# Two-layer trunk: short convolution, attention and retrieved-expert feed-forward over token chunks

A Trainium2 kernel in raw Bass, and a series of changes to it. Each change is traced through the code, then its result is given.

The kernel runs four phases, one for each pair of layer and 128-token chunk, and each phase has 16 groups of eight expert slots. For a group, GPSIMD gathers rows of peer_u and peer_v into u_ring and v_ring, the vector engine forms the dot products, the scalar engine applies Gelu and the gates and builds diagonal matrices, and the tensor engine adds the weighted rows into acc in PSUM, save four slots of the last group, which the vector engine adds. Convolution, attention, projections and routing are cut into steps, listed in PE_START, START and SIDE, which the engines work through before and between the groups. Each tensor-engine result of a step is a numbered PSUM tile: tile_filled counts tiles in tensor-engine order, and one tile_emptied semaphore per bank counts how many of its tiles have been read out. Further semaphores such as dot_done, act_done, diag_made and v_added order the group pipeline.

## The inputs

The reference program's inputs, by name, type and shape:

~~~text
x: float32 [1, 256, 1024]
mem: float32 [1, 256, 1024]
g_mix: float32 [2, 1024]
w_in_a: float32 [1, 1024, 2560]
conv_w: float32 [1, 3, 768]
w_in_b: float32 [1, 1024, 1024]
w_out: float32 [2, 1024, 1024]
g_mem: float32 [2, 1024]
w_mem_kv: float32 [2, 1024, 512]
g_kv: float32 [1024]
w_kv: float32 [1024, 1548]
b_f: float32 [12]
g_ffn: float32 [2, 1024]
peer_wq: float32 [2, 1024, 2048]
peer_keys: float32 [2, 8, 2, 128, 128]
peer_u: float32 [2, 16384, 1024]
peer_v: float32 [2, 16384, 1024]
g_final: float32 [1024]
~~~

## The kernel

This version passes the check below. Parts that the changes do not touch are left out, as marked.

~~~python
from contextlib import ExitStack
import concourse.bass as bass
from concourse import mybir
ALU = mybir.AluOpType
ACT = mybir.ActivationFunctionType
AX = mybir.AxisListType
F32 = mybir.dt.float32
U32 = mybir.dt.uint32
P = 128
D = 1024
KD = D // P
T = 256
NCH = T // P
DH = 64
CONV = 768
NB = CONV // P
NF = CONV // DH
CONV_K = 3
PC = 256
NPAIR = D // P
HEADS = 8
TOPK = 16
NKEY = 128
EPS = 1e-6
SCALE = DH ** -0.5
LOW = -3.0e38
G = 8
GROUPS = HEADS * TOPK // G
PHASES = 4
NT = 4
NT_START = 6
NW = 5
NI = 4
WARM_UP = 15
PE_LAST = G // 2
def attention_pairs(ph):
    return list(range(NB, NPAIR)) if ph < 2 else list(range(NPAIR))
def make_schedule():
    def attn(ph, *ks):
        return [("attn", ph, k) for k in ks]
    def out(ph, *cols):
        return [("out", ph, i) for i in cols]
    def conv(c, *parts):
        return [("in", c, int(p[1]), p[0]) for p in parts]
    def rms(*step):
        return ("rms", step)
    chunk0 = [*conv(0, "b0"), ("mem_k", 0), *conv(0, "u1"), ("in_q",), ("mem_v", 0), *attn(0, 0), *conv(0, "c1"),
              *attn(0, 1), *conv(0, "b1"), *attn(0, 2), *conv(0, "u2"), *attn(0, 3), *conv(0, "c2"), ("keys", 0),
              *conv(0, "b2"), *out(0, 0, 1, 2, 3)]
    chunk1 = [*conv(1, "b0", "u1", "c1"), *attn(1, 0), *conv(1, "b1"), *attn(1, 1), *conv(1, "u2"), *attn(1, 2, 3)]
    pe_start = [("consts",), rms("xnorm", 0), ("xnorm", 0), *conv(0, "u0"), rms("xnorm", 1), ("xnorm", 1),
                *conv(1, "u0"), rms("mem_rows", 0, 0), ("mem_rows", 0, 0),
                *conv(0, "c0"), rms("mem_rows", 0, 1), ("mem_rows", 0, 1), *chunk0, *conv(1, "c0"),
                rms("ffn", 0), ("ffn", 0), ("route", 0, 0), *chunk1]
    start = [("consts",), rms("xnorm", 0), ("xnorm", 0), rms("xnorm", 1), ("xnorm", 1), rms("mem_rows", 0, 0),
             *conv(0, "u0"), ("mem_rows", 0, 0), rms("mem_rows", 0, 1), *conv(1, "u0"), ("mem_rows", 0, 1),
             *conv(0, "c0"), *chunk0, rms("ffn", 0), ("ffn", 0), *conv(1, "c0"), ("route", 0, 0),
             *chunk1]
    side = {(ph, g): [] for ph in range(PHASES) for g in range(GROUPS)}
    side[0, 0] += [*conv(1, "c2", "b2"), ("route", 0, 1), *out(1, 0, 1)]
    side[0, 1] += [*out(1, 2, 3), rms("ffn", 1)]
    side[0, 2] += [("ffn", 1)]
    side[0, 5] += [("mem_rows", 1, 0)]
    side[0, 7] += [("mem_rows", 1, 1)]
    for h in range(2, HEADS):
        side[0, 2 * h - 3] += [("route", 0, h)]
    for h in range(HEADS):
        side[0, (2, 4, 6, 8, 10, 12, 13, 14)[h]] += [("route", 1, h)]
    side[0, 4] += [rms("mem_rows", 1, 0)]
    side[0, 6] += [rms("mem_rows", 1, 1)]
    side[0, 8] += [("mem_k", 1)]
    side[0, 10] += [("mem_v", 1)]
    side[0, 14] += [("keys", 1)]
    for ph in (2, 3):
        c = ph - 2
        mix = {g: side[ph - 1, g] for g in range(GROUPS)}
        mix[0] += [rms("norm", c)]
        mix[1] += [("norm", c), ("k", c, 0), ("k", c, 1), ("k", c, 2)]
        mix[2] += [("v", c, 0), ("v", c, 1), ("v", c, 2), ("forget", c)]
        mix[3] += [("qf", c, 0), ("qf", c, 1), ("qf", c, 2), ("qf", c, 3)]
        mix[4] += attn(ph, 0, 1, 2)
        mix[5] += attn(ph, 3, 4)
        mix[6] += attn(ph, 5, 6)
        mix[7] += attn(ph, 7, 8)
        mix[8] += attn(ph, 9) + out(ph, 0, 1, 2, 3) + [rms("ffn", ph)]
        mix[9] += [("ffn", ph)]
    for h in range(7):
        side[1, 9 + h] += [("route", 2, h)]
        side[2, 9 + h] += [("route", 3, h)]
    side[2, 0] += [("route", 2, 7)]
    side[3, 0] += [("route", 3, 7), ("final", 0)]
    return pe_start, start, side
PE_START, START, SIDE = make_schedule()
assert sorted(map(str, PE_START)) == sorted(map(str, START))
def step_tiles(step):
    kind = step[0]
    if kind == "consts":
        return [("gains",)]
    if kind == "xnorm":
        return [("xT", step[1], i) for i in range(2)]
    if kind == "keys":
        return [("key", step[1], i) for i in range(4)]
    if kind == "in":
        return [(step[3], *step[1:3])]
    if kind == "in_q":
        return [("qm",)]
    if kind == "mem_rows":
        return [("mT", *step[1:], i) for i in range(2)]
    if kind in ("mem_k", "mem_v"):
        return [("m" + kind[-1], step[1])]
    if kind == "norm":
        return [("nT", step[1], i) for i in range(2)]
    if kind in ("k", "v", "qf", "out"):
        return [step]
    if kind == "forget":
        return [("f", step[1]), ("cum", step[1])]
    if kind == "attn":
        _, ph, k = step
        n = len(attention_pairs(ph))
        return ([("lg", ph, k)] if k < n else []) + ([("pT", ph, k - 1)] if 1 <= k <= n else []) + \
               ([("y", ph, k - 2)] if k >= 2 else [])
    if kind == "ffn":
        return [("fT", step[1], i) for i in range(2)]
    if kind == "route":
        return [("q", *step[1:]), ("sc", *step[1:])]
    return []
STEPS = PE_START + [s for ph in range(PHASES) for g in range(GROUPS) for s in SIDE[ph, g]]
TILES = [t for s in STEPS for t in step_tiles(s)]
TILE = {t: n for n, t in enumerate(TILES)}
def place_tiles():
    bank, turn, last = {}, {}, [-1] * NT_START
    count = [0] * NT_START
    for n, t in enumerate(TILES):
        open_banks = range(NT_START if n < TILE["fT", 0, 0] else NT)
        b = min(open_banks, key=lambda i: last[i])
        bank[t], turn[t] = b, count[b]
        last[b] = n
        count[b] += 1
    return bank, turn, count
BANK, TURN, USES = place_tiles()
ROUTES = [s[1:] for s in STEPS if s[0] == "route"]
LAST_ROUTE = {ph: [r for r in ROUTES if r[0] == ph][-1] for ph in range(PHASES)}
def piece_of(tile):
    kind = tile[0]
    if kind == "mT":
        return "mem", tile[1]
    if kind == "key":
        return "keys", tile[1]
    if kind == "out":
        return (kind, 0, tile[2]) if tile[1] < 2 else tile
    if kind == "q":
        return (kind, 0, tile[2]) if tile[1] < 2 else tile
    if kind in ("u", "c", "b"):
        return kind, tile[2]
    return tile if kind in ("mk", "mv", "qm", "k", "v", "qf") else None
LAST_USE = {}
for _t in TILES:
    if piece_of(_t):
        LAST_USE[piece_of(_t)] = _t
HELD = [("c", 0), ("b", 0), ("u", 1), ("c", 1), ("b", 1), ("u", 2), ("c", 2), ("b", 2)]
GUEST = ("q", 0, 1)
PIECES = [p for p in LAST_USE if p not in HELD and p != GUEST]
PIECE = {t: n for n, t in enumerate(PIECES)}
for _n in range(NW, len(PIECES)):
    assert TILE[LAST_USE[PIECES[_n - NW]]] < min(TILE[t] for t in TILES if piece_of(t) == PIECES[_n])
def trunk(nc, x, mem, g_mix, w_in_a, conv_w, w_in_b, w_out, g_mem, w_mem_kv, g_kv, w_kv, b_f, g_ffn,
          peer_wq, peer_keys, peer_u, peer_v, g_final, out):
    u_rows = peer_u.rearrange("l n d -> (l n) d")
    v_rows = peer_v.rearrange("l n d -> (l n) d")
    NEXP = peer_u.shape[1]
    def weight_source(key):
# ... lines 172 to 176 left out
        w, col = {
            "mk": lambda: (w_mem_kv[key[1]], 0),
            "mv": lambda: (w_mem_kv[key[1]], PC),
            "u": lambda: (w_in_a[0], PC * key[1]),
            "c": lambda: (w_in_a[0], CONV + PC * key[1]),
            "b": lambda: (w_in_a[0], 2 * CONV + PC * key[1]),
            "qm": lambda: (w_in_a[0], 3 * CONV),
            "k": lambda: (w_kv, PC * key[2]),
            "v": lambda: (w_kv, CONV + PC * key[2]),
            "qf": lambda: (w_in_b[0], PC * key[2]),
            "out": lambda: (w_out[key[1] // 2], PC * key[2]),
            "q": lambda: (peer_wq[key[1] // 2], PC * key[2]),
        }[kind]()
        return w.rearrange("(k p) n -> p k n", p=P)[:, :, col:col + PC]
    with ExitStack() as ctx:
        def sb(name, shape, dt=F32):
            return ctx.enter_context(nc.sbuf_tensor(name, shape, dt))
        def sem(name):
            return ctx.enter_context(nc.semaphore(name))
        u_ring = sb("u_ring", [P, G, D])
        v_ring = sb("v_ring", [P, G, D])
        w_ring = sb("w_ring", [P, NW, KD * PC])
        xres = sb("xres", [P, NCH, D])
        xffn = sb("xffn", [P, 2, D])
        gain_row = sb("gain_row", [P, D])
        xn = sb("xn", [P, D])
        hT = sb("hT", [P, KD, T])
        fT = sb("fT", [P, 2, KD, P])
        yT = sb("yT", [P, KD, T])
        qT = sb("qT", [P, NPAIR, P])
# ... lines 207 to 218 left out
        TAIL = CONV_K - 1
# ... lines 220 to 245 left out
        rest = sb("rest", [P, 2, NKEY])
        cand = sb("cand", [P, 2, TOPK * TOPK])
        best = sb("best", [P, TOPK])
        bestpos = sb("bestpos", [P, TOPK], U32)
        poshl = sb("poshl", [P, 2, TOPK], U32)
        pick = cand[:, :, :].rearrange("p a n -> p (a n)").rearrange("p (a b) -> p a b", b=TOPK)
        picked = sb("picked", [P, 2, TOPK])
        gexp = sb("gexp", [P, TOPK])
        gstat = sb("gstat", [P, 3])
        GM, GMEM, GKV, CW = 0, 2 * KD, 4 * KD, 5 * KD
        NROW = CW + CONV_K * NB
        acc = ctx.enter_context(nc.psum_tensor("acc", [P, D], F32))
        xf = ctx.enter_context(nc.psum_tensor("xf", [P, D], F32))
        banks = [ctx.enter_context(nc.psum_tensor(f"tile{i}", [P, 512], F32)) for i in range(NT)]
        banks += [xf[:, 512 * i:512 * i + 512] for i in range(NT_START - NT)]
        x_landed = [sem(f"x_landed{i}") for i in range(NCH)]
        rows_landed = sem("rows_landed")
        wf_landed = sem("wf_landed")
        gain_row_landed = sem("gain_row_landed")
        w_landed = [sem(f"w_landed{i}") for i in range(NW)]
        held_landed = [sem(f"held_landed{i}") for i in range(len(HELD))]
        guest_landed = sem("guest_landed")
        u_landed = [sem(f"u_landed{i}") for i in range(G)]
        v_landed = [sem(f"v_landed{i}") for i in range(G)]
        consts_made = sem("consts_made")
        idx_copied = sem("idx_copied")
        gather_go = sem("gather_go")
        tile_filled = sem("tile_filled")
        tile_emptied = [sem(f"tile_emptied{i}") for i in range(NT_START)]
        xf_made = sem("xf_made")
        head_filled = sem("head_filled")
        v_added = sem("v_added")
        dot_done = sem("dot_done")
        gelu_done = sem("gelu_done")
        diag_made = sem("diag_made")
        acc_read = sem("acc_read")
        dve_done = sem("dve_done")
        xn_made = sem("xn_made")
        ms_made = sem("ms_made")
        rms_made = sem("rms_made")
        xffn_made = sem("xffn_made")
        max_made = sem("max_made")
        exp_made = sem("exp_made")
        prob_made = sem("prob_made")
        best_made = sem("best_made")
        gexp_made = sem("gexp_made")
        idx_made = [sem(f"idx_made{i}") for i in range(2)]
        gate_made = [sem(f"gate_made{i}") for i in range(2)]
        table_loaded = sem("table_loaded")
        fabs_made = sem("fabs_made")
        fexp_made = sem("fexp_made")
        logf_made = sem("logf_made")
        act_done = sem("act_done")
        y_final = sem("y_final")
        out_stored = sem("out_stored")
        def bank(key):
            return banks[BANK[key]]
        def filled(eng, key):
            eng.wait_ge(tile_filled, TILE[key] + 1)
        def emptied(eng, key):
            eng.wait_ge(tile_emptied[BANK[key]], TURN[key] + 1)
        def empties(ins, key):
            ins.then_inc(tile_emptied[BANK[key]], 1)
        def piece(key):
            if key in HELD:
                n = HELD.index(key)
                ring = (u_ring, v_ring)[n // (G // 2)]
                at = 2 * (n % (G // 2))
                return ring[:, at:at + 2, :].rearrange("p a b -> p (a b)")
            if key == GUEST:
                return kv_buf[:, 0:KD * PC]
            return w_ring[:, PIECE[key] % NW, :]
        def piece_landed(eng, key):
            if key in HELD:
                eng.wait_ge(held_landed[HELD.index(key)], 16)
            elif key == GUEST:
                eng.wait_ge(guest_landed, 16)
            else:
                eng.wait_ge(w_landed[PIECE[key] % NW], 16 * (PIECE[key] // NW + 1))
        def heads_ready(ph, h):
            return HEADS * (ph // 2) + (HEADS if ph == 1 else h + 1)
        def rms_calls():
            n = {}
            for s in STEPS + [("final", 1)]:
                if s[0] == "rms":
                    n[s[1]] = len(n)
                elif s[0] == "final":
                    n[s] = len(n)
            return n
        RMS = rms_calls()
        XN = {}
        for s in STEPS:
            if s[0] == "xnorm":
                XN[s] = ("xT", s[1], 1)
            elif s[0] == "mem_rows":
                XN[s] = ("mT", *s[1:], 1)
            elif s[0] == "norm":
                XN[s] = ("nT", s[1], 1)
        XNPOS = {s: n for n, s in enumerate(XN)}
        PAIRS = [(ph, k) for ph in range(PHASES) for k in range(len(attention_pairs(ph)))]
        PAIR = {p: n for n, p in enumerate(PAIRS)}
        block = ctx.enter_context(nc.Block())
        @block.sync
        def _(sp):
# ... lines 350 to 356 left out
            def load_gain_row(src):
                sp.dma_start(gain_row[:, :], src.partition_broadcast(P)).then_inc(gain_row_landed, 16)
# ... lines 359 to 388 left out
        def _(pool):
# ... lines 390 to 401 left out
            def when(semaphore, value):
                pool.wait_ge(semaphore, value)
                if not isinstance(value, int):
                    pool.sem_inc(gather_go, 1)
            def fetch(rows_, ring, s, column, ph, landed):
                pool.indirect_dma_start(
                    ring[:, s, :], None, rows_[:, :],
                    bass.IndirectOffsetOnAxis(idx_now[:, column + s:column + s + 1], 0),
                    element_offset=(ph // 2) * NEXP * D).then_inc(landed[s], 16)
            def held_used(s):
                filled(pool, LAST_USE[HELD[s // 2]])
            def group(ph, i, j, last=False):
                q = GROUPS * ph + NI * i + j
                turn = isinstance(i, int) and NI * i + j == GROUPS - 1
                nph = ph + 1 if turn else ph
                nxt = ((j + 1) % NI) * G
                if not last:
                    head = 0 if turn else 2 * i + (j + 1) // 2
                    when(idx_made[nph % 2], heads_ready(nph, head))
                    if turn:
                        src = idx_all[:, (nph % 2) * P:(nph % 2) * P + G]
                    else:
                        src = idx_all[:, bass.ds((ph % 2) * P + (NI * i + j + 1) * G, G)]
                    pool.tensor_copy(idx_now[:, nxt:nxt + G], src).then_inc(idx_copied, 1)
                u_first = isinstance(q, int) and q == GROUPS * PHASES - 2
                if u_first:
                    when(idx_copied, q + 2)
                    for s in range(G):
                        when(dot_done, G * q + s + 1)
                        fetch(u_rows, u_ring, s, nxt, nph, u_landed)
                for s in range(G):
                    if isinstance(q, int) and q == 0:
                        held_used(G + s)
                    else:
                        when(v_added, G * q + s + 1 - G)
                    fetch(v_rows, v_ring, s, j * G, ph, v_landed)
                    if not last and not u_first:
                        when(dot_done, G * q + s + 1)
                        if s == 0:
                            when(idx_copied, q + 2)
                        fetch(u_rows, u_ring, s, nxt, nph, u_landed)
# ... lines 443 to 460 left out
        def _(act):
            def group(q, par, ph, head):
                gate = gates[:, :, :].rearrange("p a n -> p (a n)")
                act.wait_ge(dot_done, G * q + G)
                act.wait_ge(gate_made[ph % 2], heads_ready(ph, head))
                act.activation(gelus[:, par * G:par * G + G], dots[:, par * G:par * G + G], ACT.Gelu)\
                   .then_inc(gelu_done, 1)
                act.wait_ge(gelu_done, q + 1)
                if not (isinstance(q, int) and q < 2):
                    act.wait_ge(v_added, G * q - G)
                col = (q % 32) * G if isinstance(q, int) else (q - 32) * G
                for s in range(G):
                    act.activation(gelus[:, par * G + s:par * G + s + 1], gelus[:, par * G + s:par * G + s + 1],
                                   ACT.Copy, scale=gate[:, col + s:col + s + 1]
                                   if isinstance(q, int) else gate[:, bass.ds(col + s, 1)])\
                       .then_inc(act_done, 1)
                act.wait_ge(act_done, G * q + G)
                for s in range(G):
                    act.activation(diag[:, par * G + s, :], ident[:, :], ACT.Copy,
                                   scale=gelus[:, par * G + s:par * G + s + 1]).then_inc(diag_made, 1)
            def root(step):
                act.wait_ge(ms_made, RMS[step] + 1)
                act.activation(stat[:, 1:2], stat[:, 0:1], ACT.Sqrt).then_inc(rms_made, 1)
            def copy_tile(key, dst, src):
                filled(act, key)
                empties(act.activation(dst, src, ACT.Copy), key)
            def side(step):
# ... lines 488 to 529 left out
                elif kind == "attn":
                    _, ph, k = step
                    c, pairs = ph % 2, attention_pairs(ph)
                    if k < len(pairs):
# ... lines 534 to 537 left out
                        if not fox and n >= 2:
                            filled(act, ("pT", *PAIRS[n - 2]))
                        lg = bank(("lg", ph, k))[:, :].rearrange("p (a t) -> p a t", a=2)
                        for hh in range(2):
                            src = prob[:, b, hh, 0:width] if fox else lg[:, hh, :]
# ... lines 543 to 552 left out
                    if 1 <= k <= len(pairs):
# ... lines 554 to 558 left out
                        copy_tile(("pT", ph, k - 1), probT[:, n % 2, 0:nblk, :],
                                  bank(("pT", ph, k - 1))[:, 0:nblk * P].rearrange("p (a b) -> p a b", a=nblk))
                    if k >= 2:
                        key = ("y", ph, k - 2)
                        if ph >= 2 and k == 2:
                            filled(act, ("out", ph - 2, 3))
                        copy_tile(key, yT[:, pairs[k - 2], P * c:P * c + P], bank(key)[:, 0:P])
                elif kind == "route":
                    _, ph, h = step
                    n = ROUTES.index((ph, h))
                    if n >= 2:
                        filled(act, ("sc", *ROUTES[n - 2]))
                    copy_tile(("q", ph, h), pq[:, n % 2, :, :],
                              bank(("q", ph, h))[:, 0:2 * P].rearrange("p (a b) -> p a b", a=2))
                    act.wait_ge(best_made, n + 1)
                    act.activation(gexp[:, :], best[:, :], ACT.Exp, bias=gstat[:, 0:1],
# ... lines 575 to 580 left out
            for ph in range(PHASES - 1):
                for g in range(GROUPS):
                    group(GROUPS * ph + g, g % 2, ph, g // 2)
                    for step in SIDE[ph, g]:
                        side(step)
            base = GROUPS * (PHASES - 1)
            for g in range(2):
                group(base + g, g, PHASES - 1, 0)
                for step in SIDE[PHASES - 1, g]:
                    side(step)
            with act.Fori(1, GROUPS // 2) as i:
                for par in range(2):
                    group(i * 2 + (base + par), par, PHASES - 1, i)
            root(("final", 1))
        @block.tensor
        def _(pe):
            order = iter(TILES)
            def take(key):
                assert next(order) == key, key
                if TURN[key]:
                    pe.wait_ge(tile_emptied[BANK[key]], TURN[key])
                return banks[BANK[key]]
            def done(ins):
                ins.then_inc(tile_filled, 1)
            def project(out_ap, lhs, rhs):
                for k in range(KD):
                    ins = pe.matmul(out_ap, lhs(k), rhs(k), start=(k == 0), stop=(k == KD - 1))
                return ins
            def columns_out(key, src, width):
                t = take(key)[:, 0:2 * width].rearrange("p (a b) -> p a b", a=2)
                w = piece(piece_of(key)).rearrange("p (k n) -> p k n", k=KD)
                piece_landed(pe, piece_of(key))
                for a in range(2):
                    ins = project(t[:, a, :], lambda k: w[:, k, P * a:P * a + P], src)
                done(ins)
            def tokens_out(key, src):
                t = take(key)
                w = piece(piece_of(key)).rearrange("p (k n) -> p k n", k=KD)
                piece_landed(pe, piece_of(key))
                done(project(t[:, 0:PC], src, lambda k: w[:, k, :]))
            def transposes(key, blocks):
                t = take(key)
                for i, b in enumerate(blocks):
                    ins = pe.transpose(t[:, P * i:P * i + P], b, ident[:, :])
                done(ins)
# ... lines 626 to 632 left out
            def group(q, par, slots=G):
                for s in range(slots):
                    pe.wait_ge(diag_made, G * q + s + 1)
                    pe.wait_ge(v_landed[s], 16 * q + 16)
                    for n in range(2):
                        ins = pe.matmul(acc[:, 512 * n:512 * n + 512], diag[:, par * G + s, :],
                                        v_ring[:, s, 512 * n:512 * n + 512], start=False, stop=False,
                                        skip_group_check=True)
                    ins.then_inc(v_added, 1)
            def side(step):
                kind = step[0]
                if kind == "consts":
# ... lines 645 to 647 left out
                    for _ in range(WARM_UP):
                        pe.transpose(acc[:, 0:P], ident[:, :], ident[:, :])
                elif kind in ("xnorm", "norm"):
                    pe.wait_ge(xn_made, XNPOS[step] + 1)
                    for i in range(2):
# ... lines 653 to 658 left out
                elif kind == "mem_k":
                    for c in range(NCH):
                        for i in range(2):
                            emptied(pe, ("mT", step[1], c, i))
                    columns_out(("mk", step[1]), lambda k: memT[:, k, :], T)
                elif kind == "mem_v":
                    key = ("mv", step[1])
# ... lines 666 to 792 left out
            for ph in range(PHASES - 1):
                for g in range(GROUPS):
                    for step in SIDE[ph, g]:
                        side(step)
                    if g == 0:
                        seed(ph)
                    group(GROUPS * ph + g, g % 2)
            base = GROUPS * (PHASES - 1)
            for g in range(2):
                for step in SIDE[PHASES - 1, g]:
# ... lines 803 to 805 left out
                group(base + g, g)
            with pe.Fori(1, GROUPS // 2 - 1) as i:
                for par in range(2):
                    group(i * 2 + (base + par), par)
            group(base + GROUPS - 2, 0)
            group(base + GROUPS - 1, 1, PE_LAST)
        @block.vector
        def _(dve):
            links = [0]
            def link(ins):
                ins.then_inc(dve_done, 1)
                links[0] += 1
                dve.wait_ge(dve_done, links[0])
            def group(q, par, ph):
                if not (isinstance(q, int) and q < 2):
                    dve.wait_ge(gelu_done, q - 1)
                for s in range(G):
                    dve.wait_ge(u_landed[s], 16 * q + 16)
                    dve.tensor_tensor_reduce(u_ring[:, s, :], u_ring[:, s, :], xf[:, :], 1.0, 0.0,
                                             ALU.mult, ALU.add, dots[:, par * G + s:par * G + s + 1])\
                       .then_inc(dot_done, 1)
            def place_row(ph):
                if ph:
                    dve.wait_ge(dot_done, G * GROUPS * ph)
                else:
                    for i in range(NT, NT_START):
                        dve.wait_ge(tile_emptied[i], USES[i])
                dve.tensor_copy(xf[:, :], xffn[:, ph % 2, :]).then_inc(xf_made, 1)
                dve.wait_ge(xf_made, ph + 1)
            def read_sum(ph):
                if ph < PHASES - 1:
                    dve.wait_ge(v_added, G * GROUPS * (ph + 1))
                    dve.tensor_copy(xres[:, ph % 2, :], acc[:, :]).then_inc(acc_read, 1)
                else:
                    dve.wait_ge(v_added, G * GROUPS * PHASES - G + PE_LAST)
                    dve.tensor_tensor(xres[:, ph % 2, :], acc[:, :], u_ring[:, 0, :], ALU.add).then_inc(acc_read, 1)
                dve.wait_ge(acc_read, ph + 1)
            def add_last():
                q = GROUPS * PHASES - 1
                dve.wait_ge(dot_done, G * q + G)
                dve.wait_ge(act_done, G * q + G)
                total = u_ring[:, 0, :]
                for s in range(PE_LAST, G):
                    dve.wait_ge(v_landed[s], 16 * q + 16)
# ... lines 850 to 856 left out
            def inverse_rms(step, src, scratch):
                link(dve.tensor_tensor_reduce(scratch, src, src, 1.0, 0.0, ALU.mult, ALU.add, stat[:, 3:4]))
                dve.tensor_scalar(stat[:, 0:1], stat[:, 3:4], 1.0 / D, EPS, ALU.mult, ALU.add).then_inc(ms_made, 1)
                dve.wait_ge(rms_made, RMS[step] + 1)
                link(dve.reciprocal(stat[:, 2:3], stat[:, 1:2]))
            def normalize(step, src):
                n = XNPOS[step]
                if n:
                    filled(dve, list(XN.values())[n - 1])
                inverse_rms(step, src, xn[:, :])
                dve.tensor_scalar(xn[:, :], src, stat[:, 2:3], None, ALU.mult).then_inc(xn_made, 1)
            def gained(key, dst, col):
                t = bank(key)[:, :].rearrange("p (a b) -> p a b", a=4)
                return dve.tensor_tensor(dst, t, gainT[:, col:col + 4].unsqueeze(2).to_broadcast([P, 4, P]),
                                         ALU.mult)
            def start_norm(step):
# ... lines 873 to 876 left out
                elif kind == "mem_rows":
                    _, l, c = step
                    piece_landed(dve, ("mem", l))
                    normalize(step, piece(("mem", l))[:, D * c:D * c + D])
                elif kind == "norm":
                    normalize(step, xres[:, step[1], :])
                elif kind == "ffn":
                    ph = step[1]
                    if ph >= 2:
                        filled(dve, ("fT", ph - 2, 1))
                    for i in range(4):
                        emptied(dve, ("out", ph, i))
                    rows_ = xffn[:, ph % 2, :]
                    inverse_rms(step, xres[:, ph % 2, :], rows_)
                    dve.wait_ge(gain_row_landed, 16 * (ph // 2 + 1))
# ... lines 892 to 894 left out
            def side(step):
                kind = step[0]
                if kind == "consts":
                    dve.memset(conv_in[:, :, 0:TAIL], 0.0)
                    filled(dve, ("gains",))
                    empties(dve.tensor_copy(gainT[:, 0:NROW], bank(("gains",))[:, 0:NROW]), ("gains",))
                    emptied(dve, ("gains",))
                elif kind == "rms":
                    start_norm(step[1])
                elif kind == "xnorm":
                    c = step[1]
                    for i in range(2):
                        key = ("xT", c, i)
                        filled(dve, key)
                        empties(gained(key, hT[:, 4 * i:4 * i + 4, P * c:P * c + P], GM + 4 * i), key)
                elif kind == "mem_rows":
                    _, l, c = step
                    if l:
                        filled(dve, LAST_USE[GUEST])
                    for i in range(2):
                        key = ("mT", l, c, i)
                        filled(dve, key)
                        empties(gained(key, memT[:, 4 * i:4 * i + 4, P * c:P * c + P], GMEM + KD * l + 4 * i), key)
                elif kind == "norm":
                    c = step[1]
                    filled(dve, ("qf", 0, 3) if c else ("b", 1, NB // 2 - 1))
                    for i in range(2):
                        key = ("nT", c, i)
                        filled(dve, key)
                        gained(key, hT[:, 4 * i:4 * i + 4, 0:P], GKV + 4 * i)
                        empties(gained(key, hT[:, 4 * i:4 * i + 4, P:2 * P], GM + KD + 4 * i), key)
                elif kind == "in":
                    convolve(*step[1:])
                elif kind == "forget":
                    forget(step[1])
                elif kind == "attn":
                    if step[2] < len(attention_pairs(step[1])):
                        softmax(*step[1:])
                elif kind == "out":
                    _, ph, i = step
                    filled(dve, step)
                    part = xres[:, ph % 2, PC * i:PC * i + PC]
                    empties(dve.tensor_tensor(part, part, bank(step)[:, 0:PC], ALU.add), step)
                elif kind == "ffn":
                    ph = step[1]
                    if ph >= 2:
                        filled(dve, ("q", *LAST_ROUTE[ph - 2]))
                    for i in range(2):
                        key = ("fT", ph, i)
                        filled(dve, key)
                        empties(dve.tensor_copy(fT[:, ph % 2, 4 * i:4 * i + 4, :],
                                                bank(key)[:, :].rearrange("p (a b) -> p a b", a=4)), key)
                elif kind == "route":
                    route(*step[1:])
                elif kind == "final":
                    finish(step[1])
            def convolve(c, j, part):
                if part == "u":
                    return
                key = (part, c, j)
                two = bank(key)[:, 0:2 * P].rearrange("p (a b) -> p a b", a=2)
                y = yT[:, 2 * j:2 * j + 2, P * c:P * c + P]
                tail = conv_tail[:, 2 * j:2 * j + 2, :]
                filled(dve, key)
                if part == "b":
                    empties(dve.tensor_tensor(y, two, y, ALU.mult), key)
                    return
                emptied(dve, ("u", c, j))
                if c:
                    dve.tensor_copy(conv_in[:, :, 0:TAIL], tail)
                empties(dve.tensor_tensor(conv_in[:, :, TAIL:], two, conv_u[:, :, P * c:P * c + P], ALU.mult), key)
                emptied(dve, key)
                if c == 0:
                    dve.tensor_copy(tail, conv_in[:, :, P:P + TAIL])
                for tap in range(CONV_K):
                    for a in range(2):
                        at = CW + NB * tap + 2 * j + a
                        w = gainT[:, at:at + 1]
                        src = conv_in[:, a, tap:tap + P]
                        if tap == 0:
                            ins = dve.tensor_scalar(y[:, a, :], src, w, None, ALU.mult)
                        else:
                            ins = dve.scalar_tensor_tensor(out=y[:, a, :], in0=src, scalar=w, in1=y[:, a, :],
                                                           op0=ALU.mult, op1=ALU.add)
                    link(ins)
            def forget(c):
# ... lines 981 to 983 left out
                dve.wait_ge(wf_landed, 32)
                empties(dve.tensor_tensor(z, bank(key)[:, 0:NF], b_f_row[:, :], ALU.add), key)
                emptied(dve, key)
                dve.scalar_tensor_tensor(out=az, in0=z, scalar=-1.0, in1=z, op0=ALU.mult, op1=ALU.max)\
# ... lines 988 to 997 left out
                link(dve.scalar_tensor_tensor(out=p, in0=p, scalar=1.0, in1=s, op0=ALU.add, op1=ALU.mult))
                link(dve.tensor_scalar(z, z, 0.0, None, ALU.min))
                dve.scalar_tensor_tensor(out=logf[:, c, :], in0=p, scalar=-2.0, in1=z, op0=ALU.mult,
                                         op1=ALU.add).then_inc(logf_made, 1)
                key = ("cum", c)
                filled(dve, key)
                empties(dve.tensor_scalar(csum[:, :], bank(key)[:, 0:NF], -SCALE, None, ALU.mult), key)
                emptied(dve, key)
            def softmax(ph, k):
# ... lines 1007 to 1036 left out
            def route(ph, h):
                n = ROUTES.index((ph, h))
                key = ("sc", ph, h)
                sc = bank(key)[:, 0:2 * NKEY].rearrange("p (a n) -> p a n", a=2)
                filled(dve, key)
                for a in range(2):
                    ins = dve.max(topv[:, a, 0:8], sc[:, a, :])
                link(ins)
                for a in range(2):
                    dve.max_index(topi[:, a, 0:8], topv[:, a, 0:8], sc[:, a, :])
                for a in range(2):
                    ins = dve.match_replace(rest[:, a, :], topv[:, a, 0:8], sc[:, a, :], LOW)
                empties(ins, key)
                emptied(dve, key)
                for a in range(2):
                    ins = dve.max(topv[:, a, 8:16], rest[:, a, :])
                link(ins)
                sums = cand[:, 0, :].rearrange("p (a b) -> p a b", a=TOPK)
                dve.tensor_tensor(sums, topv[:, 0, :].unsqueeze(2).to_broadcast([P, TOPK, TOPK]),
                                  topv[:, 1, :].unsqueeze(1).to_broadcast([P, TOPK, TOPK]), ALU.add)
                for a in range(2):
                    ins = dve.max_index(topi[:, a, 8:16], topv[:, a, 8:16], rest[:, a, :])
                link(ins)
                dve.tensor_copy(topf[:, :, :], topi[:, :, :])
                link(dve.max(best[:, 0:8], cand[:, 0, :]))
                link(dve.match_replace(cand[:, 1, :], best[:, 0:8], cand[:, 0, :], LOW))
                dve.tensor_scalar(gstat[:, 0:1], best[:, 0:1], -1.0, None, ALU.mult)
                dve.max(best[:, 8:16], cand[:, 1, :]).then_inc(best_made, 1)
                dve.wait_ge(best_made, n + 1)
                dve.max_index(bestpos[:, 0:8], best[:, 0:8], cand[:, 0, :])
                link(dve.max_index(bestpos[:, 8:16], best[:, 8:16], cand[:, 1, :]))
                dve.tensor_scalar(poshl[:, 0, :], bestpos[:, :], 4, None, ALU.logical_shift_right)
                link(dve.tensor_scalar(poshl[:, 1, :], bestpos[:, :], TOPK - 1, None, ALU.bitwise_and))
                link(dve.tensor_tensor(pick,
                                       poshl[:, :, :].rearrange("p a n -> p (a n)").unsqueeze(2)
                                       .to_broadcast([P, 2 * TOPK, TOPK]),
                                       iota16[:, :].unsqueeze(1).to_broadcast([P, 2 * TOPK, TOPK]), ALU.is_equal))
                four = pick.rearrange("p (a n) b -> p a n b", a=2)
                link(dve.tensor_tensor(four, four, topf[:, :, :].unsqueeze(2).to_broadcast([P, 2, TOPK, TOPK]),
                                       ALU.mult))
                link(dve.tensor_reduce(picked[:, :, :].rearrange("p a n -> p (a n)"), pick, AX.X, ALU.add))
                if ph >= 2:
                    dve.wait_ge(idx_copied, GROUPS * (ph - 1))
                at = (ph % 2) * P + TOPK * h
                dve.scalar_tensor_tensor(out=idx_all[:, at:at + TOPK], in0=picked[:, 0, :], scalar=float(NKEY),
                                         in1=picked[:, 1, :], op0=ALU.mult, op1=ALU.add).then_inc(idx_made[ph % 2], 1)
                dve.wait_ge(gexp_made, n + 1)
                link(dve.reciprocal(gstat[:, 2:3], gstat[:, 1:2]))
                if ph >= 2:
                    dve.wait_ge(diag_made, G * GROUPS * (ph - 1))
                dve.tensor_scalar(gates[:, ph % 2, TOPK * h:TOPK * h + TOPK], gexp[:, :], gstat[:, 2:3], None,
                                  ALU.mult).then_inc(gate_made[ph % 2], 1)
            def finish(c):
                if c:
                    dve.wait_ge(out_stored, 16)
                else:
                    filled(dve, ("nT", 1, 1))
                inverse_rms(("final", c), xres[:, c, :], xn[:, :])
                dve.wait_ge(gain_row_landed, 48)
                dve.scalar_tensor_tensor(out=xn[:, :], in0=xres[:, c, :], scalar=stat[:, 2:3], in1=gain_row[:, :],
                                         op0=ALU.mult, op1=ALU.mult).then_inc(y_final, 1)
            dve.wait_ge(consts_made, 7)
            for step in START:
                side(step)
            for ph in range(PHASES - 1):
                place_row(ph)
                for g in range(GROUPS):
                    group(GROUPS * ph + g, g % 2, ph)
                    if g == 0 and ph:
                        read_sum(ph - 1)
                    for step in SIDE[ph, g]:
                        side(step)
            last = PHASES - 1
            base = GROUPS * last
            place_row(last)
            for g in range(2):
                group(base + g, g, last)
                if g == 0:
                    read_sum(last - 1)
                for step in SIDE[last, g]:
                    side(step)
            with dve.Fori(1, GROUPS // 2) as i:
                for par in range(2):
                    group(i * 2 + (base + par), par, last)
            add_last()
            read_sum(last)
            finish(1)
_INS = ["x", "mem", "g_mix", "w_in_a", "conv_w", "w_in_b", "w_out", "g_mem", "w_mem_kv", "g_kv", "w_kv", "b_f",
        "g_ffn", "peer_wq", "peer_keys", "peer_u", "peer_v", "g_final"]
def kernel(**inputs):
# ... lines 1127 to 1132 left out
    for name in _INS:
        a = _np.ascontiguousarray(inputs[name])
        arrays[f"in_{name}_dram"] = a
        args.append(nc.dram_tensor(f"in_{name}_dram", a.shape, _mybir.dt.from_np(a.dtype), kind="ExternalInput").ap())
    shape = inputs["x"].shape
    args.append(nc.dram_tensor("out_dram", shape, _mybir.dt.float32, kind="ExternalOutput").ap())
# ... lines 1139 to 1142 left out
~~~

## The check

Each version is built for the chip and then run in the instruction-level simulator with its race detector on. The run must end, and the outputs must be finite and agree with the reference within bounds. A version can fail by a data race (a PSUM bank conflict among them), a semaphore race, a deadlock, NaN or inf, wrong values, a read of memory that it has not written, or a refusal by the build. The simulator fills memory that was never written with NaN and refuses most reads of bytes that still belong to an earlier tile.

## Change 1, to the kernel above

~~~diff
--- before.py
+++ after.py
@@ -27,8 +27,7 @@
 G = 8
 GROUPS = HEADS * TOPK // G
 PHASES = 4
-NT = 4
-NT_START = 6
+NT = 6
 NW = 5
 NI = 4
 WARM_UP = 15
@@ -127,17 +126,6 @@
 STEPS = PE_START + [s for ph in range(PHASES) for g in range(GROUPS) for s in SIDE[ph, g]]
 TILES = [t for s in STEPS for t in step_tiles(s)]
 TILE = {t: n for n, t in enumerate(TILES)}
-def place_tiles():
-    bank, turn, last = {}, {}, [-1] * NT_START
-    count = [0] * NT_START
-    for n, t in enumerate(TILES):
-        open_banks = range(NT_START if n < TILE["fT", 0, 0] else NT)
-        b = min(open_banks, key=lambda i: last[i])
-        bank[t], turn[t] = b, count[b]
-        last[b] = n
-        count[b] += 1
-    return bank, turn, count
-BANK, TURN, USES = place_tiles()
 ROUTES = [s[1:] for s in STEPS if s[0] == "route"]
 LAST_ROUTE = {ph: [r for r in ROUTES if r[0] == ph][-1] for ph in range(PHASES)}
 def piece_of(tile):
@@ -255,9 +243,7 @@
         GM, GMEM, GKV, CW = 0, 2 * KD, 4 * KD, 5 * KD
         NROW = CW + CONV_K * NB
         acc = ctx.enter_context(nc.psum_tensor("acc", [P, D], F32))
-        xf = ctx.enter_context(nc.psum_tensor("xf", [P, D], F32))
         banks = [ctx.enter_context(nc.psum_tensor(f"tile{i}", [P, 512], F32)) for i in range(NT)]
-        banks += [xf[:, 512 * i:512 * i + 512] for i in range(NT_START - NT)]
         x_landed = [sem(f"x_landed{i}") for i in range(NCH)]
         rows_landed = sem("rows_landed")
         wf_landed = sem("wf_landed")
@@ -271,8 +257,7 @@
         idx_copied = sem("idx_copied")
         gather_go = sem("gather_go")
         tile_filled = sem("tile_filled")
-        tile_emptied = [sem(f"tile_emptied{i}") for i in range(NT_START)]
-        xf_made = sem("xf_made")
+        tile_emptied = [sem(f"tile_emptied{i}") for i in range(NT)]
         head_filled = sem("head_filled")
         v_added = sem("v_added")
         dot_done = sem("dot_done")
@@ -299,13 +284,13 @@
         y_final = sem("y_final")
         out_stored = sem("out_stored")
         def bank(key):
-            return banks[BANK[key]]
+            return banks[TILE[key] % NT]
         def filled(eng, key):
             eng.wait_ge(tile_filled, TILE[key] + 1)
         def emptied(eng, key):
-            eng.wait_ge(tile_emptied[BANK[key]], TURN[key] + 1)
+            eng.wait_ge(tile_emptied[TILE[key] % NT], TILE[key] // NT + 1)
         def empties(ins, key):
-            ins.then_inc(tile_emptied[BANK[key]], 1)
+            ins.then_inc(tile_emptied[TILE[key] % NT], 1)
         def piece(key):
             if key in HELD:
                 n = HELD.index(key)
@@ -597,9 +582,10 @@
             order = iter(TILES)
             def take(key):
                 assert next(order) == key, key
-                if TURN[key]:
-                    pe.wait_ge(tile_emptied[BANK[key]], TURN[key])
-                return banks[BANK[key]]
+                n = TILE[key]
+                if n >= NT:
+                    pe.wait_ge(tile_emptied[n % NT], n // NT)
+                return banks[n % NT]
             def done(ins):
                 ins.then_inc(tile_filled, 1)
             def project(out_ap, lhs, rhs):
@@ -821,17 +807,9 @@
                     dve.wait_ge(gelu_done, q - 1)
                 for s in range(G):
                     dve.wait_ge(u_landed[s], 16 * q + 16)
-                    dve.tensor_tensor_reduce(u_ring[:, s, :], u_ring[:, s, :], xf[:, :], 1.0, 0.0,
+                    dve.tensor_tensor_reduce(u_ring[:, s, :], u_ring[:, s, :], xffn[:, ph % 2, :], 1.0, 0.0,
                                              ALU.mult, ALU.add, dots[:, par * G + s:par * G + s + 1])\
                        .then_inc(dot_done, 1)
-            def place_row(ph):
-                if ph:
-                    dve.wait_ge(dot_done, G * GROUPS * ph)
-                else:
-                    for i in range(NT, NT_START):
-                        dve.wait_ge(tile_emptied[i], USES[i])
-                dve.tensor_copy(xf[:, :], xffn[:, ph % 2, :]).then_inc(xf_made, 1)
-                dve.wait_ge(xf_made, ph + 1)
             def read_sum(ph):
                 if ph < PHASES - 1:
                     dve.wait_ge(v_added, G * GROUPS * (ph + 1))
@@ -1099,7 +1077,6 @@
             for step in START:
                 side(step)
             for ph in range(PHASES - 1):
-                place_row(ph)
                 for g in range(GROUPS):
                     group(GROUPS * ph + g, g % 2, ph)
                     if g == 0 and ph:
@@ -1108,7 +1085,6 @@
                         side(step)
             last = PHASES - 1
             base = GROUPS * last
-            place_row(last)
             for g in range(2):
                 group(base + g, g, last)
                 if g == 0:
~~~

The change removes the PSUM row xf with place_row, gives all six tile banks one round-robin order by TILE[key] % NT, and has group read xffn directly. Two things are to be checked: whether xffn[:, ph % 2, :] holds phase ph's finished row for every tensor_tensor_reduce of that phase, and whether the waits on tile_emptied let take refill each bank only after its last reader, without deadlock.

The step ("rms", ("ffn", ph)) writes `rows_ = xffn[:, ph % 2, :]` on the vector engine: in START for phase 0, then in SIDE[0, 1], SIDE[1, 8] and SIDE[2, 8]. Each precedes its phase's groups, with the waits `filled(dve, ("fT", ph, i))` between. Half 0 is rewritten in SIDE[1, 8], while phase 1 reads half 1. By then `read_sum(0)` has waited for v_added 128, which rests on phase 0's 128 dots; `read_sum(1)`, at 256, covers half 1. Every dot meets its own row.

acc takes two banks and the tiles six, all eight that the Trainium skill's PSUM page gives. Tile n waits for n // 6 increments, one per earlier tile of its bank, so tile n - 6 has been read.

No step has more than four tiles, and START reads only tiles 3, 6, 9 and 36 late, each behind two further tiles, so no reader of tile n - 6 needs tile n. Inside a phase, readers run group q before SIDE, but wait for v_added of at most G * q, which the tensor engine's earlier groups supply.

Verdict: it passes the check.

Result: the version passed the check.

## Change 2, on top of change 1

~~~diff
--- before.py
+++ after.py
@@ -924,6 +924,8 @@
                                                 bank(key)[:, :].rearrange("p (a b) -> p a b", a=4)), key)
                 elif kind == "route":
                     route(*step[1:])
+                elif kind == "sum":
+                    read_sum(step[1])
                 elif kind == "final":
                     finish(step[1])
             def convolve(c, j, part):
@@ -1061,7 +1063,7 @@
                 dve.wait_ge(gexp_made, n + 1)
                 link(dve.reciprocal(gstat[:, 2:3], gstat[:, 1:2]))
                 if ph >= 2:
-                    dve.wait_ge(diag_made, G * GROUPS * (ph - 1))
+                    dve.wait_ge(act_done, G * GROUPS * (ph - 1))
                 dve.tensor_scalar(gates[:, ph % 2, TOPK * h:TOPK * h + TOPK], gexp[:, :], gstat[:, 2:3], None,
                                   ALU.mult).then_inc(gate_made[ph % 2], 1)
             def finish(c):
~~~

The change adds a "sum" branch to the vector engine's side that calls read_sum, and makes route wait on act_done instead of diag_made before writing gates. Two things are to be checked: whether act_done at G * GROUPS * (ph - 1) covers every read of the gates half being overwritten, and whether read_sum runs exactly once for each phase.

In `group` the scalar engine reads gates as `scale=gate[:, col + s:col + s + 1]` in eight Copy activations, each with `.then_inc(act_done, 1)`. Its own `act.wait_ge(act_done, G * q + G)` fixes the count: group q's gate reads are finished at G * q + G. The diag activations after them scale by gelus, not gates. For phase 2, route waits for 8 * 16 * 1 = 128, that is groups 0 to 15, whose col + s covers 0 to 127. That is half 0, the half that `gates[:, ph % 2, ...]` overwrites. Phase 3 waits for 256, and groups 16 to 31 read columns 128 to 255, half 1. ("route", 2, 0) stands in SIDE[1, 9], behind the vector engine's group 25 and read_sum(0), whose wait for v_added 128 already rests on those gate reads, so the new wait cannot hang; read_sum(1) does the same for phase 3.

make_schedule emits no step of kind "sum", so the new branch is never entered. The phase loop calls read_sum(0) and read_sum(1), the two-group loop read_sum(2), and the tail read_sum(3). Four increments of acc_read meet waits for 1, 2, 3 and 4.

Verdict: it passes the check.

Result: the version passed the check.

## Change 3, on top of change 1

~~~diff
--- before.py
+++ after.py
@@ -27,11 +27,13 @@
 G = 8
 GROUPS = HEADS * TOPK // G
 PHASES = 4
-NT = 6
+NT = 4
+NT_START = 6
 NW = 5
 NI = 4
 WARM_UP = 15
 PE_LAST = G // 2
+ROUTE_PARTS = 2
 def attention_pairs(ph):
     return list(range(NB, NPAIR)) if ph < 2 else list(range(NPAIR))
 def make_schedule():
~~~

The change sets NT from 6 to 4, so that tiles rotate over four PSUM banks, and defines the constants NT_START and ROUTE_PARTS. Two things are to be checked: whether bank, emptied, empties and take agree on bank and count for every tile, and whether the orders of PE_START, START and SIDE let each tile be emptied before take needs its bank four tiles later.

`bank`, `empties`, `emptied` and `take` all compute the bank as TILE[key] % NT, and banks and tile_emptied both have NT entries. With NT = 4, tile n has n // 4 earlier tiles in its bank, each adding one increment, and `take` waits for n // NT. It passes only when tile n - 4 has been read. NT_START and ROUTE_PARTS enter none of these expressions.

In `step_tiles` no step has more than four tiles, the four "key" tiles, so the step holding tile n - 4 ends before tile n. START and PE_START share chunk0 and chunk1. Only tiles 3, 6, 9 and 36 are read late in START, behind tiles 5, 8, 11 and 38, while their banks are next wanted by tiles 7, 10, 13 and 40.

In a phase the tensor engine runs SIDE[ph, g] before group q and the readers run it after. Their group q, `read_sum` included, needs v_added of at most G * q, supplied by tensor-engine groups up to q - 1, which precede that SIDE. No circle forms.

Verdict: it passes the check.

Result: the version passed the check.

## Change 4, to the kernel above

~~~diff
--- before.py
+++ after.py
@@ -299,7 +299,7 @@
         y_final = sem("y_final")
         out_stored = sem("out_stored")
         def bank(key):
-            return banks[BANK[key]]
+            return banks[TILE[key] % NT]
         def filled(eng, key):
             eng.wait_ge(tile_filled, TILE[key] + 1)
         def emptied(eng, key):
~~~

The change makes bank(key) select banks[TILE[key] % NT] instead of banks[BANK[key]], leaving take, emptied and empties as they are. Two things are to be checked: whether bank(key) names, for every tile, the bank that take(key) gave the tensor engine to fill, and whether the tile_emptied semaphore that empties increments guards the bank that was read.

`place_tiles` opens six banks to every tile before ("fT", 0, 0). Tiles 0 to 3 go to banks 0 to 3. Tile 4, ("xT", 1, 0), finds `last` at [0, 1, 2, 3, -1, -1], so its BANK is 4 and `take` hands the tensor engine banks[4], which is xf[:, 0:512]. `bank` now gives 4 % NT = 0. In chunk 1's "xnorm" step the vector engine waits for tile_filled 5, and `gained` reads `bank(key)[:, :]`, all 512 columns of banks[0]. The tile placed there is ("gains",), whose content is NROW = 5 * 8 + 3 * 6 = 58 columns. The transposed rows lie in xf, and the read runs into columns of banks[0] that nothing has filled.

`empties` on that read increments tile_emptied[4], while the bank read is 0. `take` for tile 6, ("u", 1, 0), waits on bank 0 only for TURN = 1, the gains, so that wait does not cover this read. Any harm from that comes later: before ("u", 1, 0) the tensor engine also waits in `emptied` for ("xT", 1, 0), whose increment this read makes, and tile 4 is the first key on which the two mappings disagree.

Verdict: it reads memory that it has not written, or goes out of bounds.

Result: the version read memory that it had not written, or went out of bounds.

~~~text
RuntimeError: Attempt to read data for psum tensor tile0 (id: 3) accessed memory that's partially uninitialized
~~~
